# Re-layout of the output-row staging tiles (`out_rows`, `back_x`) and of the final row stores

A Trainium2 kernel in raw Bass, reviewed for correctness before it was run.

## The reference

~~~python
import math
import jax, jax.numpy as jnp
from jax import lax
import numpy as np
D_MODEL = 2048
BATCH = 1
SEQ = 512
DEPTH = 1
DEC_BATCH = 8
DEC_SEQ = 8
PAST_LEN = 4096
PAGE_SIZE = 128
CONV_DIM = D_MODEL
CONV_WIDTH = 3
GLA_HEADS = 4
GLA_DK_TOT = D_MODEL // 2
GLA_DV_TOT = D_MODEL
GLA_DK = GLA_DK_TOT // GLA_HEADS
GLA_DV = GLA_DV_TOT // GLA_HEADS
GLA_RANK = 16
GLA_TAU = 16.0
GLA_CHUNK = 64
NORM_EPS = 1e-6
SPLITS = (D_MODEL, D_MODEL, CONV_DIM, CONV_DIM, CONV_DIM, CONV_DIM,
          GLA_DK_TOT, GLA_DK_TOT, GLA_DV_TOT, GLA_DV_TOT, GLA_RANK)
IN_WIDTH = 2 * D_MODEL + 4 * CONV_DIM + 2 * GLA_DK_TOT + 2 * GLA_DV_TOT + GLA_RANK
kernel_name = "hybrid_shortconv_gla_step"
def rmsnorm(x, g):
    x32 = x.astype(jnp.float32)
    y = x32 * lax.rsqrt(jnp.mean(x32 * x32, axis=-1, keepdims=True) + NORM_EPS)
    return (y * g.astype(jnp.float32)).astype(x.dtype)
def gla_chunked(q, k, v, log_a, s0):
    B, L, H, K = q.shape
    V = v.shape[-1]
    c = math.gcd(L, GLA_CHUNK)
    n = L // c
    def blocks(t):
        return jnp.moveaxis(t.astype(jnp.float32).reshape(B, n, c, H, t.shape[-1]), 1, 0)
    mask = jnp.tril(jnp.ones((c, c), dtype=bool))[None, :, :, None, None]
    def step(S, inp):
        qc, kc, vc, ac = inp
        b = jnp.cumsum(ac, axis=1)
        diff = b[:, :, None] - b[:, None, :]
        decay = jnp.exp(jnp.where(mask, diff, -jnp.inf))
        scores = jnp.sum(qc[:, :, None] * kc[:, None, :] * decay, axis=-1)
        o_intra = jnp.einsum('btsh,bshv->bthv', scores, vc)
        o_inter = jnp.einsum('bthk,bhkv->bthv', qc * jnp.exp(b), S)
        b_last = b[:, -1]
        k_dec = kc * jnp.exp(b_last[:, None] - b)
        S_new = jnp.exp(b_last)[..., None] * S + jnp.einsum('bshk,bshv->bhkv', k_dec, vc)
        return S_new, o_intra + o_inter
    S_fin, o = lax.scan(step, s0.astype(jnp.float32), (blocks(q), blocks(k), blocks(v), blocks(log_a)))
    o = jnp.moveaxis(o, 0, 1).reshape(B, L, H, V)
    return o, S_fin
def mixer_layer(x, conv_buf, gla_state, norm_g, w_in, conv_w, w_alpha2, b_alpha,
                gla_norm_g, w_branch_a, w_branch_b, w_out):
    B, L, _ = x.shape
    h = rmsnorm(x, norm_g)
    proj = jnp.einsum('bld,dp->blp', h, w_in)
    idx = np.cumsum(SPLITS)[:-1].tolist()
    ga, gb, cB, cC, cx, cg, q, k, v, gg, lr = jnp.split(proj, idx, axis=-1)
    u = cC * cx
    u_pad = jnp.concatenate([conv_buf.astype(u.dtype), u], axis=1)
    conv = u_pad[:, 0:L] * conv_w[0]
    for j in range(1, CONV_WIDTH):
        conv = conv + u_pad[:, j:j + L] * conv_w[j]
    za = cB * conv * jax.nn.silu(cg)
    branch_a = jnp.einsum('blc,cd->bld', za, w_branch_a)
    new_buf = u_pad[:, L:]
    qh = q.reshape(B, L, GLA_HEADS, GLA_DK) * (GLA_DK ** -0.5)
    kh = k.reshape(B, L, GLA_HEADS, GLA_DK)
    vh = v.reshape(B, L, GLA_HEADS, GLA_DV)
    a_logit = (jnp.einsum('blr,rk->blk', lr, w_alpha2) + b_alpha).astype(jnp.float32)
    log_a = (jax.nn.log_sigmoid(a_logit) / GLA_TAU).reshape(B, L, GLA_HEADS, GLA_DK)
    o, S_new = gla_chunked(qh, kh, vh, log_a, gla_state)
    o = rmsnorm(o, gla_norm_g).astype(x.dtype)
    zb = o.reshape(B, L, GLA_DV_TOT) * jax.nn.silu(gg)
    branch_b = jnp.einsum('blv,vd->bld', zb, w_branch_b)
    merged = jax.nn.sigmoid(ga) * branch_a + jax.nn.sigmoid(gb) * branch_b
    x = x + jnp.einsum('bld,de->ble', merged, w_out)
    return x, new_buf, S_new
def setup_inputs(seed: int = 0) -> dict:
    key = jax.random.key(seed)
    ks = jax.random.split(key, 16)
    f32 = jnp.float32
    x_prompt = jax.random.normal(ks[0], (BATCH, SEQ, D_MODEL), f32)
    x_sample = jax.random.normal(ks[1], (DEC_BATCH, DEC_SEQ, D_MODEL), f32)
    state_conv = jax.random.normal(ks[2], (DEPTH, DEC_BATCH, CONV_WIDTH - 1, CONV_DIM), f32)
    state_gla = 0.5 * jax.random.normal(ks[3], (DEPTH, DEC_BATCH, GLA_HEADS, GLA_DK, GLA_DV), f32)
    norm_g = 1.0 + 0.02 * jax.random.normal(ks[4], (DEPTH, D_MODEL), f32)
    w_in = jax.random.normal(ks[5], (DEPTH, D_MODEL, IN_WIDTH), f32) * D_MODEL ** -0.5
    conv_w = jax.random.normal(ks[6], (DEPTH, CONV_WIDTH, CONV_DIM), f32) * CONV_WIDTH ** -0.5
    w_alpha2 = jax.random.normal(ks[7], (DEPTH, GLA_RANK, GLA_DK_TOT), f32) * GLA_RANK ** -0.5
    b_alpha = 0.01 * jax.random.normal(ks[8], (DEPTH, GLA_DK_TOT), f32)
    gla_norm_g = 1.0 + 0.02 * jax.random.normal(ks[9], (DEPTH, GLA_DV), f32)
    w_branch_a = jax.random.normal(ks[10], (DEPTH, CONV_DIM, D_MODEL), f32) * CONV_DIM ** -0.5
    w_branch_b = jax.random.normal(ks[11], (DEPTH, GLA_DV_TOT, D_MODEL), f32) * GLA_DV_TOT ** -0.5
    w_out = jax.random.normal(ks[12], (DEPTH, D_MODEL, D_MODEL), f32) * D_MODEL ** -0.5
    final_norm_g = 1.0 + 0.02 * jax.random.normal(ks[13], (D_MODEL,), f32)
    return {"x_prompt": x_prompt, "x_sample": x_sample, "state_conv": state_conv,
            "state_gla": state_gla, "norm_g": norm_g, "w_in": w_in, "conv_w": conv_w,
            "w_alpha2": w_alpha2, "b_alpha": b_alpha, "gla_norm_g": gla_norm_g,
            "w_branch_a": w_branch_a, "w_branch_b": w_branch_b, "w_out": w_out,
            "final_norm_g": final_norm_g}
def reference(x_prompt, x_sample, state_conv, state_gla, norm_g, w_in, conv_w, w_alpha2,
              b_alpha, gla_norm_g, w_branch_a, w_branch_b, w_out, final_norm_g):
    xp = x_prompt
    xs = x_sample
    Bp = x_prompt.shape[0]
    conv_p, gla_p, conv_s, gla_s = [], [], [], []
    for l in range(DEPTH):
        params = (norm_g[l], w_in[l], conv_w[l], w_alpha2[l], b_alpha[l], gla_norm_g[l],
                  w_branch_a[l], w_branch_b[l], w_out[l])
        buf0 = jnp.zeros((Bp, CONV_WIDTH - 1, CONV_DIM), xp.dtype)
        s0 = jnp.zeros((Bp, GLA_HEADS, GLA_DK, GLA_DV), jnp.float32)
        xp, bp, sp = mixer_layer(xp, buf0, s0, *params)
        xs, bs, ss = mixer_layer(xs, state_conv[l], state_gla[l], *params)
        conv_p.append(bp)
        gla_p.append(sp)
        conv_s.append(bs)
        gla_s.append(ss)
    y_prompt = rmsnorm(xp, final_norm_g)
    y_sample = rmsnorm(xs, final_norm_g)
    return (y_prompt, y_sample, jnp.stack(conv_p), jnp.stack(gla_p), jnp.stack(conv_s), jnp.stack(gla_s))
_drawn_inputs = setup_inputs
def setup_inputs(seed=0):
    import zlib
    import numpy as np
    out = dict(_drawn_inputs(seed))
    spreads = {}
    factors = {'b_alpha': 8.0, 'gla_norm_g': 8.0, 'final_norm_g': 2.773}
    for name, (base, spread) in spreads.items():
        noise = np.random.default_rng([zlib.crc32(name.encode()), seed]).standard_normal(out[name].shape)
        drawn = base * np.exp(spread * noise) if base else spread * noise
        out[name] = __import__('jax').numpy.asarray(drawn.astype(out[name].dtype))
    for name, factor in factors.items():
        out[name] = (out[name] * factor).astype(out[name].dtype)
    return out
~~~

## The kernel before

This version passed the check below.

Parts that the change does not touch are left out, as marked.

~~~python
from contextlib import ExitStack
import concourse.bass as bass
from concourse import mybir
ALU = mybir.AluOpType
ACT = mybir.ActivationFunctionType
AX_X = mybir.AxisListType.X
F32 = mybir.dt.float32
F32R = mybir.dt.float32r
U8 = mybir.dt.uint8
P = 128
EPS = 1e-6
TAU = 16.0
LEVELS = [64, 32, 16, 8, 4, 2, 1]
NLEVEL = len(LEVELS) + 1
STEPS = ["k"] * 2 + ["q"] * 2 + ["v"] * 4
NSTEP = len(STEPS)
NHALF = 2 * NSTEP
GATE_UNITS = 8
AT_LOGITS = 0
AT_MASKS = 3
AT_KD = (7, 8)
AT_KEYS = 10
AT_LEVEL = (8, 9, 10, 11, 12, 13, 14, 15)
AT_V = (10, 12, 14, 16)
AT_SEQ = (18, 19, 20, 21, 22, 23, 24, 25)
AT_CHUNK = (17, 18, 19, 20, 26)
AT_MEAN = (18, 19, 20, 22, 28)
PRODUCTS = ("a11 b11", "s1 t1", "s2 t2", "a12 b21", "s3 t3", "s4 b22", "a22 t4")
NPROD = len(PRODUCTS)
STORED = ("b11", "t3", "b21", "b22", "t1", "t2", "t4")
RING = 3
SOURCE = ("a11", "a21", "a11", "a12", "a21", "a12", "a22")
SLOTS = (("y11", 0, 1, "y21", 2, "y22", 3),
# ... lines 34 to 36 left out
AHEAD = ((4, 6), (4, 6))
SPLITS = ({-35: 4, -21: 6, -4: 0, 4: 1, 6: 2, 8: 3, 10: 5},
          {-35: 4, -21: 6, -4: 0, 4: 1, 6: 2, 8: 3, 10: 5})
FIRST = [(kind, m) for m in range(8) for kind in ("c", "x", "b", "g")]
FIRST += [("o", m) for m in range(8)]
FIRST += [("ga", m) for m in range(GATE_UNITS // 2, 8)] + [("gb", m) for m in range(8)]
PAIRS_G, PAIRS_B, PAIRS_O = len(FIRST), 8, 8
U_X = 4 * 8
PAIR_A, PAIR_B, PAIR_C = PAIRS_G, PAIRS_G + PAIRS_B, PAIRS_G + 2 * PAIRS_B
NPAIR = PAIR_C + PAIRS_O
A_PAIRS = (1, 2, 3, 4, 5, 6, 7, 0)
MADE = 3
WAY = {2: 3, 1: 4, 5: 5, 3: 6, 6: 7}
SPLIT_WAY = (4, 2)
C_HI = ((2, 0, 3, 7), (4, 1, 0, 7), (5, 0, 7, 8), (6, 1, 7, 8), (6, 2, 7, 8), (8, 3, 0, 8), (8, 4, 7, 8), (10, 5, 0, 8),
        (11, 6, 0, 8))
C_LO = ((2, 0, 3, 7), (4, 1, 0, 7), (5, 0, 7, 8), (6, 1, 7, 8), (7, 2, 7, 8), (8, 3, 0, 8), (9, 4, 7, 8), (10, 5, 0, 8),
        (11, 6, 0, 8))
PLACES, AWAY = 3, 5
SLOTS_S = 4
NG = NPAIR * NPROD
LAST_ORDER = (0, 1, 2, 4, 5, 3, 6)
def hybrid_kernel(nc, x_prompt, x_sample, state_conv, state_gla, norm_g, w_in, conv_w, w_alpha2,
                  b_alpha, gla_norm_g, w_branch_a, w_branch_b, w_out, final_norm_g,
                  const_f32,
                  y_prompt, y_sample, new_conv_prompt, new_gla_prompt, new_conv_sample, new_gla_sample):
    D = x_prompt.shape[2]
    TP = x_prompt.shape[1]
    NS, LS = x_sample.shape[0], x_sample.shape[1]
    TS = NS * LS
    T = TP + TS
    H, DK, DV = state_gla.shape[2:]
    RANK = w_alpha2.shape[1]
    KT = D // P
    NT = TP // P
    KK, VV = DK // P, DV // P
    CH = KT // H
    UNIT = KT * P
    LR_LO = 32
    G_S = TP // 2
    KH = KT // 2
    SCALED_BY_DVE, SCALED_BY_ACT = (3, 0, 1), (4, 2)
    HALF = T // 2
    LAST = T - P
    S0 = P - TS
    NB = NT + NS
# ... lines 83 to 96 left out
    zt_d = nc.dram_tensor("zt_d", [2, NPROD, P, KH, HALF], F32, kind="Internal").ap()
    zs_d = nc.dram_tensor("zs_d", [2, len(AHEAD[1]), 2, P, KH, HALF], F32, kind="Internal").ap()
    o_d = nc.dram_tensor("o_d", [KT, P, T], F32, kind="Internal").ap()
    c_d = nc.dram_tensor("c_d", [P, KT * 2 * NS + 64], F32, kind="Internal").ap()
    gate_d = nc.dram_tensor("gate_d", [2, KT, P, T], F32, kind="Internal").ap()
    ma_d = nc.dram_tensor("ma_d", [KT, P, T], F32, kind="Internal").ap()
    zw_d = nc.dram_tensor("zw_d", [len(WAY) - 1, P, KH, HALF], F32, kind="Internal").ap()
    zp_d = nc.dram_tensor("zp_d", [len(SPLIT_WAY), 2, P, KH, HALF], F32, kind="Internal").ap()
    rows_d = nc.dram_tensor("rows_d", [AWAY, P, (NT + 1) * 2 * P], F32, kind="Internal").ap()
    ctx = ExitStack()
    with ctx:
# ... lines 108 to 110 left out
        ctx.enter_context(nc.sbuf_tensor("arena", [P, arena_bytes // 4], F32))
        size = {F32: 4, F32R: 4, U8: 1}
        cursor = {"at": base}
        def put(name, shape, dt):
            t = nc.alloc_sbuf_tensor_at(name, shape, dt, offset=cursor["at"])
            n = size[dt]
            for s in shape[1:]:
# ... lines 118 to 125 left out
        HU = KH * P
        def piece(name, at, dt=F32):
            return nc.alloc_sbuf_tensor_at(name, [P, HU], dt, offset=at)
        piece_of = {"a11": [piece("pa11_0", raw_at[1]), piece("pa11_1", hi_at[1] + HU * 4)],
                    "a22": [piece("pa22_0", raw_at[1] + HU * 4), piece("pa22_1", raw_at[0] + HU * 4)],
# ... lines 131 to 137 left out
        gate_tile = put("gate_tile", [P, 2, T], F32)
        state_3 = nc.alloc_sbuf_tensor_at("state_3", [P, KK, DV], F32, offset=gate_at)
        assert KK * DV <= 2 * T
        conv_state = nc.alloc_sbuf_tensor_at("conv_state", [P, KT, 2 * NS], F32, offset=gate_at)
        mix_at = cursor["at"]
        mix_tile = put("mix_tile", [P, 2, T], F32)
        u_row = nc.alloc_sbuf_tensor_at("u_row", [P, 2, TP + 2], F32, offset=mix_at)
        stat = put("stat", [P, 64], F32)
        eps = put("eps", [P, 1], F32)
        v2_at = cursor["at"]
        v2 = put("v2", [P, 2, DV], F32R)
        q_state = nc.alloc_sbuf_tensor_at("q_state", [P, DV], F32, offset=v2_at)
        nsq = put("nsq", [P, P], F32)
        pair = put("pair", [P, TS], F32)
        e5, v_2, v_3, e1 = (nc.alloc_sbuf_tensor_at(f"part{n}", [P, HALF], F32, offset=v2_at + n * HALF * 4)
                            for n in range(4))
        assert v2_at + 4 * HALF * 4 <= cursor["at"]
        square_c = nc.alloc_sbuf_tensor_at("square_c", [P, 3 * P], F32, offset=v2_at)
        parts = put("parts", [P, (PAIRS_O + 1) * (NT + 1)], F32)
        y_at = cursor["at"]
        act_y = put("act_y", [P, KT, 2, T], F32R)
        y_end = cursor["at"]
        y_f32 = nc.alloc_sbuf_tensor_at("y_f32", [P, KT, 2, T], F32, offset=y_at)
        g_at = cursor["at"]
        act_x = put("act_x", [P, 4, 2, KH, HALF], F32R)
        x_f32 = nc.alloc_sbuf_tensor_at("x_f32", [P, 4, 2, KH, HALF], F32, offset=g_at)
        QUARTER = 2 * KH * HALF * 4
        arena_end = base + arena_bytes
        assert cursor["at"] <= arena_end, cursor["at"] - arena_end
        OUT_N = (NT + 1) * 2 * P
        out_rows = nc.alloc_sbuf_tensor_at("out_rows", [P, PLACES, OUT_N + 2 * P], F32, offset=g_at + 2 * QUARTER)
        back_y = nc.alloc_sbuf_tensor_at("back_y", [P, PLACES, NT + 1, T], F32,
                                         offset=y_at + (KH * 2 * T + HALF) * 4)
        back_x = nc.alloc_sbuf_tensor_at("back_x", [P, AWAY - PLACES, NT + 1, 2 * P], F32,
                                         offset=g_at + 3 * QUARTER)
        assert PLACES * (OUT_N + 2 * P) * 4 <= QUARTER and SLOTS[3][0:2] == ("y22", 3)
        gate_r = nc.alloc_sbuf_tensor_at("gate_r", [P, 2, T], F32R, offset=gate_at)
        mix_r = nc.alloc_sbuf_tensor_at("mix_r", [P, 2, T], F32R, offset=mix_at)
        cursor["at"] = g_at
        x_rows = put("x_rows", [P, NT + 1, D], F32)
        vec_rows = put("vec_rows", [P, P], F32)
        conv_rows = put("conv_rows", [2 * NS, D], F32)
        g_rows = put("g_rows", [P, D], F32)
        staging_end = cursor["at"]
        cursor["at"] = g_at
        cum = put("cum", [P, KK, T], F32)
        dec = put("dec", [P, KK, T], F32)
        qk = put("qk", [P, 2, KK, T], F32)
        assert cursor["at"] == g_at + QUARTER
        LR_ROWS = (0, 32, 64, 96)
        LR_END = LR_ROWS[-1] + RANK
        lr_at = cursor["at"]
        lr_t = put("lr_t", [P, T], F32)
        lr_r = nc.alloc_sbuf_tensor_at("lr_r", [P, T], F32R, offset=lr_at)
        reset = put("reset", [P, T], F32)
        masks = put("masks", [P, NLEVEL, P], U8)
# ... lines 194 to 197 left out
        q_pad = put("q_pad", [P, 2, KK, 2, TS // 2], F32)
        assert cursor["at"] == g_at + 2 * QUARTER
        states = put("states", [P, SLOTS_S - 1, KK, DV], F32)
        kd_rows = put("kd_rows", [P, NT, DK], F32)
        kd_one_at = cursor["at"]
        kd_one = put("kd_one", [P, DK], F32R)
        sq_s = nc.alloc_sbuf_tensor_at("sq_s", [P, VV * TS], F32, offset=kd_one_at)
        assert VV * TS <= DK
        ssq = put("ssq", [P, P], F32)
        rstd = put("rstd", [P, P], F32)
        assert cursor["at"] == g_at + 3 * QUARTER
        v_rows = put("v_rows", [P, NT + 1, DV], F32)
        assert cursor["at"] >= staging_end
# ... lines 211 to 217 left out
        assert cursor["at"] <= arena_end, cursor["at"] - arena_end
        u_smp = nc.alloc_sbuf_tensor_at("u_smp", [P, 2, NS, LS + 2], F32, offset=g_at + 4 * QUARTER)
        assert g_at + 4 * QUARTER + 2 * NS * (LS + 2) * 4 <= arena_end
        square_b = nc.alloc_sbuf_tensor_at("square_b", [P, 2 * P], F32, offset=g_at + 4 * QUARTER)
        assert g_at + 4 * QUARTER + 2 * P * 4 <= arena_end
        mask_stage = mix_tile[:, :, :].rearrange("p a t -> p (a t)")[:, 0:NLEVEL * P]
        def spare(k):
# ... lines 225 to 229 left out
        acc = [ctx.enter_context(nc.psum_tensor(f"acc{n}", [P, 1024], F32)) for n in range(2)]
        bank = ctx.enter_context(nc.psum_tensor("bank", [P, 4, 512], F32))
# ... lines 232 to 237 left out
        NVEC = cgla + VV
        G4 = 4
        NXT = (NT + 1) * (KT // G4)
        S = {}
        def sem(name):
            S[name] = ctx.enter_context(nc.semaphore(name))
# ... lines 244 to 277 left out
        PER_BUF = {"a11": 2, "a22": 2, "a21": 1, "a12": 1}
# ... lines 279 to 299 left out
        START = 1
        block = ctx.enter_context(nc.Block())
        U_BODY = 1
        U_O = U_BODY + H * NSTEP + GATE_UNITS
        NH = 2 * (U_O - 1)
        NCH = NT + 1
        EARLY, LATE = range(NT - 1, NT + 1), range(0, NT - 1)
# ... lines 307 to 320 left out
        def state_of(j):
            n = j % SLOTS_S
            return states[:, n, :, :] if n < SLOTS_S - 1 else state_3[:, :, :]
        def wait_turn(eng, s, value):
            eng.wait_ge(s, value)
            eng.sem_inc(passed, 1)
        def load_unit(sp, u, src, par):
            if u >= 2:
                wait_turn(sp, lo_ready, u - 1 + START)
            k, c = src.shape[1], src.shape[2]
            sp.dma_start(raw[par][:, :].rearrange("p (k c) -> p k c", k=k), src).then_inc(raw_in[par], 16)
        def round_hi(act, u, par, turns):
            act.wait_ge(raw_in[par], 16 * turns)
# ... lines 334 to 342 left out
        PASSES = ((0, 0), (0, 1), (1, 0))
# ... lines 344 to 350 left out
        def aheads(f):
            return sum(len(AHEAD[n]) for n in range(f + 1))
        def split_count(f, p):
            return 4 + NPROD * f + list(SPLITS[f].values()).index(p) + 1
# ... lines 355 to 394 left out
        GATES_A = 16 * (PAIRS_B + 1)
# ... lines 396 to 398 left out
            return y_f32[:, KH + n, 0, HALF:T]
        def made_at(m, p):
            if p == 0 or m == PAIRS_B - 1:
                return raw_slice(p, m)
            if p in WAY:
                return way(WAY[p])
            return mix_tile[:, 0, HALF:T]
        def high_at(p):
            return gate_r[:, 0, HALF:T] if p == 4 else gate_r[:, 1, 0:HALF]
        def low_at(p):
            return mix_r[:, 0, HALF:T] if p == 4 else mix_r[:, 1, 0:HALF]
        def c_split(order, p):
            return 4 + 2 * NPROD + MADE + max(n for n, c in enumerate(order) if c[1] == p) + 1
        def landed(p):
            return 16 * (2 + 2 * (p in AHEAD[0]) + 1 + (p in SPLIT_WAY or p == 1))
        def place(m):
            return (m + 1) % PLACES
        def rows_of(m, tiles, n0=0, n1=2):
            ap = out_rows[:, place(m), 0:OUT_N].rearrange("p (t c) -> p t c", c=2 * P)
            return ap[:, tiles[0]:tiles[-1] + 1, n0 * P:n1 * P]
        def parts_of_row(t):
            return ((0, back_y[:, :, t, 0:2 * P]), (PLACES * 2 * P, back_x[:, :, t, :]),
                    (AWAY * 2 * P, out_rows[:, :, t * 2 * P:(t + 1) * 2 * P]))
        def store_rows(eng, t, scaled, before, done):
            r0 = S0 if t == NT else 0
            to = ys_rows if t == NT else y_prompt[0, t * P:(t + 1) * P, :]
            for n, (c, part) in enumerate(parts_of_row(t)):
                eng.wait_ge(scaled, 3 * before + n + 1)
                w = part.shape[1] * 2 * P
                eng.dma_start(to[:, c:c + w].rearrange("t (q c) -> t q c", c=2 * P), part[r0:P]).then_inc(done, 16)
        @block.sync
        def _(sp):
            sp.dma_start(ident[:, :], const_f32[:, 0:P]).then_inc(ident_in, 16)
            sp.dma_start(g_rows[0:1, :], norm_g[0:1, :]).then_inc(g_in, 16)
            sp.dma_start(x_rows[:, 0, :], x_prompt[0, 0:P, :]).then_inc(x_in[0], 16)
            for t in range(1, NT):
                sp.dma_start(x_rows[:, t, :], x_prompt[0, t * P:(t + 1) * P, :]).then_inc(x_in[t], 16)
                if t == 2:
                    sp.wait_ge(zeroed, 1)
                    sp.dma_start(raw[0][:, :].rearrange("p (k c) -> p k c", k=KT)[:, :, 0:RANK],
                                 w_in_k[:, :, c_lr:c_lr + RANK]).then_inc(raw_in[0], 16)
            sp.dma_start(x_rows[0:TS, NT, :], xs_rows).then_inc(x_in[NT], 16)
            def unit_src(u):
                i, s = divmod(u - U_BODY, NSTEP)
                if i == H:
                    return w_in_k[:, :, c_ga + s * P:c_ga + (s + 1) * P]
                n = s - STEPS.index(STEPS[s])
                c = {"k": c_k + i * DK, "q": c_q + i * DK, "v": c_v + i * DV}[STEPS[s]] + n * P
# ... lines 447 to 449 left out
            def load_piece(u, name):
                half = (name in ("a12", "a22")) * 1
                c = tiles_of(u)[name in ("a21", "a22")] * P
                if u < PAIR_A:
                    c += {"c": c_cc, "x": c_cx, "b": c_cb, "g": c_cg, "o": c_gg, "ga": c_ga, "gb": c_gb}[FIRST[u][0]]
                    src = w_in_h[half][:, :, c:c + P]
                else:
                    src = (w_a_h, w_b_h, w_o_h)[phase_of(u) - 1][half][:, :, c:c + P]
                sp.dma_start(piece_of[name][u % 2][:, :].rearrange("p (k c) -> p k c", k=KH), src
                             ).then_inc(piece_in[name][u % 2], 16)
            def load_operand(f, p):
# ... lines 461 to 516 left out
            for t in SCALED_BY_DVE:
                store_rows(sp, t, y_dve, SCALED_BY_DVE.index(t), y_out_sp)
            sp.wait_ge(y_out_sp, 16 * 3 * len(SCALED_BY_DVE))
        @block.gpsimd
        def _(pool):
# ... lines 522 to 537 left out
            def load_w2(i):
                for r0 in LR_ROWS:
                    pool.dma_start(w2_rows[r0:r0 + RANK, :], w_alpha2[0, :, i * DK:(i + 1) * DK]).then_inc(w2_in, 16)
            nc.gpsimd.memset(w2_rows[:, :], 0.0).then_inc(zeroed, 1)
            pool.wait_ge(zeroed, 2)
# ... lines 543 to 684 left out
            def load_quarter(m, n, j):
                cols = slice(j * HALF, (j + 1) * HALF)
                pool.dma_start(gate_tile[:, n, cols], gate_d[1, 2 * m + n][:, cols]).then_inc(gate_in[n], 16)
                pool.dma_start(mix_tile[:, n, cols], ma_d[2 * m + n][:, cols]).then_inc(ma_in[n], 16)
            for n in range(2):
                pool.wait_ge(ma_out[n], 16 * (PAIRS_B - 1))
# ... lines 691 to 702 left out
                pool.dma_start(zp_d[0, 0, :, m, :], high_at(4).bitcast(F32)).then_inc(t3_out, 16)
                pool.dma_start(zp_d[0, 1, :, m, :], low_at(4).bitcast(F32)).then_inc(t3_out, 16)
                pool.wait_ge(c_made, 2 * m + 2)
                pool.dma_start(zw_d[2:4, :, m, :].rearrange("q p t -> p q t"), y_f32[:, KH + 6:KH + 8, 0, HALF:T]
                               ).then_inc(way_out, 16)
                pool.wait_ge(t_lo, 2 * m + 2)
                pool.dma_start(zp_d[1, 0, :, m, :], high_at(2).bitcast(F32)).then_inc(t2_out, 16)
                pool.dma_start(zp_d[1, 1, :, m, :], low_at(2).bitcast(F32)).then_inc(t2_out, 16)
                for n in range(2):
                    pool.wait_ge(gate_in[n], GATES_A + 32 * m + 16)
                    pool.wait_ge(ma_in[n], 32 * m + 16)
                    pool.wait_ge((t3_out, t2_out)[n], 32 * (m + 1))
                    load_quarter(m + 1, n, 1 - n)
            def load_rows(m):
                cols = slice(m * 2 * P, (m + 1) * 2 * P)
                at = rows_of(m, range(NT + 1))
                for dst, src in ((at[:, 0:NT, :], x_prompt[0].rearrange("(t p) c -> p t c", p=P)[:, :, cols]),
                                 (at[0:S0, NT, :], x_prompt[0, LAST:TP, cols]), (at[S0:P, NT, :], xs_rows[:, cols]),
                                 (out_rows[:, place(m), OUT_N:], final_norm_g[cols].partition_broadcast(P))):
                    pool.dma_start(dst, src).then_inc(x_row_in[place(m)], 16)
            for m in range(PAIRS_O):
                pool.wait_ge(prod_done, NPROD * (PAIR_C + m - 1) + (3 if m else NPROD + 5))
                if m >= PLACES:
                    pool.wait_ge(away_out, 16 * (m - PLACES + 1))
                load_rows(m)
                if 2 <= m < AWAY + 2:
                    pool.wait_ge(weighted, m - 1)
                    pool.dma_start(rows_d[m - 2], out_rows[:, place(m - 2), 0:OUT_N]).then_inc(away_out, 16)
            pool.wait_ge(away_out, 16 * AWAY)
            pool.wait_ge(prod_done, NPROD * (NPAIR - 1) + 1)
            for m in range(PLACES):
                pool.dma_start(back_y[:, m, :, 0:2 * P], rows_d[m].rearrange("p (t c) -> p t c", c=2 * P)
                               ).then_inc(back_in, 16)
            pool.wait_ge(prod_done, NPROD * (NPAIR - 1) + 2)
            for m in range(PLACES, AWAY):
                pool.dma_start(back_x[:, m - PLACES, :, :], rows_d[m].rearrange("p (t c) -> p t c", c=2 * P)
                               ).then_inc(back_in, 16)
            for t in SCALED_BY_ACT:
                store_rows(pool, t, y_act, SCALED_BY_ACT.index(t), y_out)
            pool.wait_ge(y_out, 16 * 3 * len(SCALED_BY_ACT))
        MID = TP // 2
        PAIRED = NT // 2
        def block_of(c):
            return c if c < PAIRED else PAIRED + NT - 1 - c
        def half_parts(j):
            left = HALF - MID
            if j == 0:
                return (slice(0, MID), slice(0, MID)), (slice(MID, HALF), slice(TP - 1, TP - 1 - left, -1))
            return (slice(0, TP - HALF), slice(TP - 1 - left, MID - 1, -1)), (slice(TP - HALF, HALF), slice(TP, T))
        def queries(tokens, l, turned=False):
            if l == len(LEVELS):
                return tokens
            B = LEVELS[l]
            first = 0 if turned else B
            return tokens.rearrange("p (c n) -> p c n", n=2 * B)[:, :, first:first + B]
        def of_both(tile, l, keys, ref=False):
            B = LEVELS[l]
            at = (0 if keys else MID) + ((B - 1 if keys else B) if ref else 0)
            first = tile[:, at:at + 1]
            return bass.AP(tensor=first.tensor, offset=first.offset,
                           ap=[list(first.ap[0]), [2 * B, MID // (2 * B)],
                               [(MID + 1 if ref else MID + B) if keys else -(MID + 1) if ref else B - MID, 2],
                               [0 if ref else 1, B]])
        def blocks_of(tile, l, keys):
            B = LEVELS[l]
            return tile[:, 0 if keys else MID:MID if keys else TP].rearrange("p (c h n) -> p c h n", h=2, n=B)
        def row_blocks(g):
            W = TS // 2
# ... lines 771 to 786 left out
        def _(act):
            A = nc.scalar.activation
            def row_squares(t):
# ... lines 790 to 793 left out
                A(w_lo[1][0:n, :], x_rows[0:n, t, :], ACT.Square,
                  accum_out=stat[0:n, t:t + 1]).then_inc(sq_done, 1)
            def row_roots(first, last):
                act.wait_ge(sq_done, last + 1)
                A(stat[:, 16 + first:17 + last], stat[:, first:last + 1], ACT.Sqrt, bias=eps[:, :], scale=1.0 / D
                  ).then_inc(rms_in, 1)
            def row_root(t):
# ... lines 801 to 824 left out
            def split_hi(g):
                u, p = g // NPROD, product_at(g)
                src = source_of(g)
                if p in (0, 3, 6):
                    act.wait_ge(piece_in[src][u % 2], 16 * (u // PER_BUF[src] + 1))
                else:
                    act.wait_ge(w_sum, sums_before(g))
                if g >= RING:
                    act.wait_ge(prod_done, g - RING + 1)
                A(ring_hi[g % RING][:, :], piece_of[src][u % 2][:, :], ACT.Copy).then_inc(part_hi, 1)
            def save_half(v):
                (i, n), j = divmod(v // 2, NSTEP), v % 2
                cols = slice(j * HALF, (j + 1) * HALF)
                act.wait_ge(half_done, v + 1)
                src = half_bank[v % 2][:, 0:HALF]
                if i == H:
                    if j == 0:
                        if n:
                            act.wait_ge(extra_out, 16 * n)
                        else:
                            act.wait_ge(v_turned, VV * H)
                    A(mix_tile[:, 1, cols], src, ACT.Sigmoid).then_inc(half_saved, 1)
                elif n < 4:
                    if i and n + j == 0:
# ... lines 849 to 864 left out
            def chunk_outputs(i, c):
# ... lines 866 to 874 left out
                if c % 2 and 2 * i + c // 2:
                    act.wait_ge(o_out[1], 16 * (2 * i + c // 2))
                A(o_c[:, c % 2, :, :], ap, ACT.Copy).then_inc(chunk_sq, 1)
            def root(h, i, c):
                w = P if c < NT else TS
# ... lines 880 to 917 left out
            def level_exp(i, l):
                act.wait_ge(lvl_diff, i * len(LEVELS) + l + 1)
                B = LEVELS[l]
                for half, sign in ((0, -1), (1, 1)):
# ... lines 922 to 1002 left out
            save_half(NH - 1)
            def save(u, b, dst, p):
                act.wait_ge(prod_done, end_of(u, p))
                A(dst[:, :], psum_of(u)[b], ACT.Copy).then_inc(part_saved, 1)
            def gate(u, n, j, c):
                dst = mix[u % 2][:, n, j * HALF:(j + 1) * HALF]
                if c is None:
                    act.wait_ge(prod_done, NPROD * u + NPROD)
                    A(dst, psum_of(u)[1], ACT.Sigmoid, scale=-1.0).then_inc(c21_act, 1)
                else:
                    act.wait_ge(c, u + 1)
                    A(dst, dst, ACT.Sigmoid, scale=-1.0 if n else 1.0).then_inc(act_self, 1)
            def sigmoid(u, k, n, src):
                z = closed_before(u)
                if k < 3:
# ... lines 1018 to 1020 left out
                if 4 * z + k >= 2:
                    act.wait_ge(sig_read, 4 * z + k - 1)
                A(sig[:, k % 2, :], src, ACT.Sigmoid, scale=-1.0 if n else 1.0).then_inc(sig_set, 1)
            def save_tails(r):
                act.wait_ge(tail_turned, r + 1)
# ... lines 1026 to 1034 left out
            def rest_hi(n):
# ... lines 1036 to 1046 left out
                if k1 == KH and p:
                    act.wait_ge(c_made, 2 * PAIRS_B - (0 if p in (3, 6) else 1))
                A(slot_of(SLOTS[3][p], 0)[:, k0:k1, :], src, ACT.Copy).then_inc(x_hi, 1)
            def squares(m, tiles, n0, n1, group, count):
                act.wait_ge(squared, count)
                junk = mix[(PAIR_C + min(m, PAIRS_O - 2)) % 2][:, :, :].rearrange("p a t -> p (a t)")
# ... lines 1053 to 1062 left out
            for u in range(NPAIR):
                kind = kind_of(u)
                last = kind_of(u - 1) if u else "branch"
                for p in range(NPROD):
# ... lines 1067 to 1128 left out
                    if u > PAIR_C and p == (5 if u < NPAIR - 1 else 4):
                        act.wait_ge(out_sum, 2 * (u - PAIR_C))
                        squares(u - 1 - PAIR_C, range(NT + 1), 0, 2, u - 1 - PAIR_C, u - 1 - PAIR_C)
            def root_out(tiles, count):
                act.wait_ge(mean_sq, count)
                A(stat[:, 16 + tiles[0]:16 + tiles[-1] + 1], stat[:, 8 + tiles[0]:8 + tiles[-1] + 1], ACT.Sqrt
                  ).then_inc(rms_out, 1)
            def scale_row(t, count):
                act.wait_ge(y_rstd, count)
                act.wait_ge(weighted, PAIRS_O - 1 + count)
                if count == 1:
                    act.wait_ge(back_in, 16 * AWAY)
                for n, (_, part) in enumerate(parts_of_row(t)):
                    if n == 1 and count == 1:
                        save_c21(NPAIR - 1)
                    A(part, part, ACT.Copy, scale=stat[:, 24 + t:25 + t]).then_inc(y_act, 1)
            L = PAIRS_O - 1
            act.wait_ge(out_sum, 2 * L + 1)
# ... lines 1147 to 1154 left out
        def _(pe):
# ... lines 1156 to 1179 left out
            WARM = (10, 8, 8, 8, 0)
            CODE_AT = 4
# ... lines 1182 to 1241 left out
            def level(i, l):
# ... lines 1243 to 1246 left out
                if l < len(LEVELS):
                    pe.wait_ge(lvl_ready, i * len(LEVELS) + l + 1)
                    for a in range(PAIRED):
                        for kk in range(KK):
# ... lines 1251 to 1504 left out
        def _(dve):
            V = nc.vector
# ... lines 1507 to 1638 left out
            def level_diff(i, l):
                if l == 0:
                    dve.wait_ge(kd_turned, 2 * i + 1)
                B = LEVELS[l]
# ... lines 1643 to 1653 left out
            def level_mult(i, l):
                B = LEVELS[l]
                if l == 0:
                    dve.wait_ge(half_saved, NHALF * i + 8)
                dve.wait_ge(lvl_exp, i * len(LEVELS) + l + 1)
                for kk in range(KK):
                    for keys in (True, False):
# ... lines 1661 to 2104 left out
            def rest_lo(n):
                _, p, k0, k1 = C_LO[n]
                slot = SLOTS[3][p]
                src = slot_of(slot, 1, True)[:, k0:k1, :]
                if p == 0 and k1 == KH:
                    src = e1[:, :].rearrange("p (k t) -> p k t", k=1)
                dve.wait_ge(x_hi, 4 + 2 * NPROD + MADE + [c[1:] for c in C_HI].index(C_LO[n][1:]) + 1)
                V.tensor_tensor(slot_of(slot, 1)[:, k0:k1, :], src, slot_of(slot, 0)[:, k0:k1, :].bitcast(F32),
                                ALU.subtract).then_inc(x_lo, 1)
            def out_pair(u, p):
# ... lines 2115 to 2117 left out
                n, j, a, b, read = terms(u, p)
                dst = quarter(mix[u % 2], n, j)
                if p == (3 if u < NPAIR - 1 else 4) and m >= 2:
                    dve.wait_ge(out_turned, 2 * m - 2)
                    dve.wait_ge(squared, m - 1)
                parts_ready(u, p)
                if n:
                    V.scalar_tensor_tensor(out=dst, in0=a, scalar=-1.0, in1=b, op0=ALU.mult, op1=ALU.subtract
                                           ).then_inc(read, 1)
                else:
                    V.tensor_tensor(dst, a, b, ALU.add).then_inc(read, 1)
            def add_rows(m, n):
                if n == 0:
                    dve.wait_ge(x_row_in[place(m)], 64 * (m // PLACES + 1))
                dve.wait_ge(out_turned, 2 * m + n + 1)
                dst = rows_of(m, range(NT + 1), n, n + 1)
                V.tensor_tensor(dst, dst, acc[1][:, 0:(NT + 1) * P].rearrange("p (t c) -> p t c", c=P), ALU.add
                                ).then_inc(out_sum, 1)
            L = PAIRS_O - 1
            def add_last(tiles, n0, n1, src, count):
                dve.wait_ge(out_turned, count)
                dst = rows_of(L, tiles, n0, n1)
                return V.tensor_tensor(dst, dst, src.rearrange("p (t c) -> p t c", t=len(tiles)), ALU.add
                                       ).then_inc(out_sum, 1)
            def of_tiles(at, tiles):
                return stat[:, at + tiles[0]:at + tiles[-1] + 1]
            def means(tiles, groups, count):
                dve.wait_ge(squared, count)
                sums = parts[:, 0:groups * (NT + 1)].rearrange("p (m t) -> p t m", t=NT + 1)
                link(V.tensor_reduce(of_tiles(0, tiles), sums[:, tiles[0]:tiles[-1] + 1, :], AX_X, ALU.add))
                V.tensor_scalar(of_tiles(8, tiles), of_tiles(0, tiles), 1.0 / D, EPS, ALU.mult, ALU.add
                                ).then_inc(mean_sq, 1)
            def weight(m, tiles, count):
                dve.wait_ge(squared, count)
                dst = rows_of(m, tiles)
                g = out_rows[:, place(m), OUT_N:].rearrange("p (o c) -> p o c", o=1).to_broadcast([P, len(tiles), 2 * P])
                V.tensor_tensor(dst, dst, g, ALU.mult).then_inc(weighted, 1)
            first = {"c": conv_c, "x": conv_x, "b": conv_b, "g": close_add, "o": close_add, "ga": gates, "gb": gates}
            dve.wait_ge(half_saved, NH)
            V.memset(u_row[:, :, 0:2], 0.0)
            for u in range(NPAIR):
                kind = kind_of(u)
                last = kind_of(u - 1) if u else "branch"
                for p in range(NPROD):
                    g = u * NPROD + p
                    v, q = (u, product_at(g - 1)) if p else (u - 1, NPROD - 1)
                    if g and q >= 3:
                        stage = (branch_a, branch_b, out_pair)[phase_of(v) - 1] if v >= PAIR_A else first[FIRST[v][0]]
                        stage(v, q)
                    if g and g + 3 < NG and product_at(g + 3) in (1, 2, 4, 5):
                        add_pieces(g + 3)
                    if g + 2 < NG:
                        split_lo(g + 2)
                    if g == 0:
# ... lines 2172 to 2185 left out
                    if kind in ("g", "o") and p >= 5:
                        close_mult(u, p - 2)
                    if last in ("g", "o") and p < 2:
                        close_mult(u - 1, p + 5)
                    if last in ("g", "o") and p == 1:
                        close_sums(u - 1)
                    for h, start in ((1, PAIR_A), (2, PAIR_B)):
# ... lines 2193 to 2211 left out
                    if u == NPAIR - 1 and p == 5:
                        dve.wait_ge(x_row_in[place(L)], 64 * (L // PLACES + 1))
                        add_last(EARLY, 0, 2, acc[1][:, 0:4 * P], 2 * L + 1)
                    if m >= 0 and p == (6 if u < NPAIR - 1 else 5):
                        weight(m, range(NT + 1), m + 1)
                    if u == NPAIR - 1 and p == 5:
                        means(EARLY, PAIRS_O, L + 1)
            def roots(tiles, count):
                dve.wait_ge(rms_out, count)
                refined(of_tiles(16, tiles), of_tiles(8, tiles), None, of_tiles(24, tiles), of_tiles(32, tiles))
                dve.sem_inc(y_rstd, 1)
            def scale_row(t, count):
                dve.wait_ge(weighted, L + count)
                inverse = stat[:, 24 + t:25 + t]
                for n, (_, part) in enumerate(parts_of_row(t)):
                    at = place(L) if n == 2 else part.shape[1]
                    ins = V.tensor_scalar(part[:, 0:at], part[:, 0:at], inverse, None, ALU.mult)
                    if n == 2:
                        last = part[:, at, :]
                        ins = V.scalar_tensor_tensor(out=last, in0=last, scalar=inverse, in1=out_rows[:, at, OUT_N:],
                                                     op0=ALU.mult, op1=ALU.mult)
                    ins.then_inc(y_dve, 1)
            def last_squares():
                rows = rows_of(L, LATE, 1, 2)
                junk = square_c[:, :].rearrange("p (t c) -> p t c", c=P)
                dve.wait_ge(out_sum, 2 * L + 3)
                link(V.tensor_tensor(junk, rows, rows, ALU.mult))
                g = (L + 1) * (NT + 1) + LATE[0]
                link(V.tensor_reduce(parts[:, g:g + len(LATE)], junk, AX_X, ALU.add))
            weight(L, [SCALED_BY_ACT[0]], L + 1)
            roots(EARLY, 1)
            dve.wait_ge(back_in, 16 * AWAY)
            add_last(LATE, 0, 1, acc[1][:, 4 * P:7 * P], 2 * L + 2)
            scale_row(SCALED_BY_DVE[0], 1)
            add_last(LATE, 1, 2, bank[:, 0, 0:3 * P], 2 * L + 3)
            last_squares()
            means(LATE, PAIRS_O + 1, L + 2)
            weight(L, [SCALED_BY_ACT[1]], L + 2)
# ... lines 2250 to 2252 left out
_INS = ["x_prompt", "x_sample", "state_conv", "state_gla", "norm_g", "w_in", "conv_w", "w_alpha2", "b_alpha",
        "gla_norm_g", "w_branch_a", "w_branch_b", "w_out", "final_norm_g"]
def _constants(tp, ns, ls):
    import numpy as np
# ... lines 2257 to 2268 left out
def kernel(**inputs):
# ... lines 2270 to 2275 left out
    for name in _INS:
        a = _np.ascontiguousarray(inputs[name])
        arrays[f"in_{name}"] = a
        args.append(nc.dram_tensor(f"in_{name}", a.shape, _mybir.dt.from_np(a.dtype), kind="ExternalInput").ap())
# ... lines 2280 to 2283 left out
    args.append(nc.dram_tensor("in_const_f32", a.shape, _mybir.dt.float32, kind="ExternalInput").ap())
# ... lines 2285 to 2287 left out
    for n, shape in enumerate(outs):
        args.append(nc.dram_tensor(f"out_{n}", shape, _mybir.dt.float32, kind="ExternalOutput").ap())
    hybrid_kernel(nc, *args)
    res = _run(nc, [arrays], core_ids=[0])
    return tuple(res.results[0][f"out_{n}"] for n in range(len(outs)))
~~~

## The change

The last phase keeps three column pairs of output rows in `out_rows` and brings five others back into `back_y` and `back_x` before the final scaling. The change puts the row tile outside and the place inside, so that the columns of one row tile lie side by side in `out_rows` and in `back_x`. Two of the three final stores of a row tile then become one contiguous run per partition, 3072 and 2048 bytes, instead of 1024-byte pieces. The final norm weights move to the extra tile index `NT + 1`.

~~~diff
--- before.py
+++ after.py
@@ -164,12 +164,12 @@
         QUARTER = 2 * KH * HALF * 4
         arena_end = base + arena_bytes
         assert cursor["at"] <= arena_end, cursor["at"] - arena_end
         OUT_N = (NT + 1) * 2 * P
-        out_rows = nc.alloc_sbuf_tensor_at("out_rows", [P, PLACES, OUT_N + 2 * P], F32, offset=g_at + 2 * QUARTER)
+        out_rows = nc.alloc_sbuf_tensor_at("out_rows", [P, NT + 2, PLACES, 2 * P], F32, offset=g_at + 2 * QUARTER)
         back_y = nc.alloc_sbuf_tensor_at("back_y", [P, PLACES, NT + 1, T], F32,
                                          offset=y_at + (KH * 2 * T + HALF) * 4)
-        back_x = nc.alloc_sbuf_tensor_at("back_x", [P, AWAY - PLACES, NT + 1, 2 * P], F32,
+        back_x = nc.alloc_sbuf_tensor_at("back_x", [P, NT + 1, AWAY - PLACES, 2 * P], F32,
                                          offset=g_at + 3 * QUARTER)
         assert PLACES * (OUT_N + 2 * P) * 4 <= QUARTER and SLOTS[3][0:2] == ("y22", 3)
         gate_r = nc.alloc_sbuf_tensor_at("gate_r", [P, 2, T], F32R, offset=gate_at)
         mix_r = nc.alloc_sbuf_tensor_at("mix_r", [P, 2, T], F32R, offset=mix_at)
@@ -413,20 +413,24 @@
             return 16 * (2 + 2 * (p in AHEAD[0]) + 1 + (p in SPLIT_WAY or p == 1))
         def place(m):
             return (m + 1) % PLACES
         def rows_of(m, tiles, n0=0, n1=2):
-            ap = out_rows[:, place(m), 0:OUT_N].rearrange("p (t c) -> p t c", c=2 * P)
-            return ap[:, tiles[0]:tiles[-1] + 1, n0 * P:n1 * P]
+            return out_rows[:, tiles[0]:tiles[-1] + 1, place(m), n0 * P:n1 * P]
         def parts_of_row(t):
-            return ((0, back_y[:, :, t, 0:2 * P]), (PLACES * 2 * P, back_x[:, :, t, :]),
-                    (AWAY * 2 * P, out_rows[:, :, t * 2 * P:(t + 1) * 2 * P]))
+            return ((0, back_y[:, :, t, 0:2 * P]), (PLACES * 2 * P, back_x[:, t, :, :]),
+                    (AWAY * 2 * P, out_rows[:, t, :, :]))
         def store_rows(eng, t, scaled, before, done):
             r0 = S0 if t == NT else 0
             to = ys_rows if t == NT else y_prompt[0, t * P:(t + 1) * P, :]
             for n, (c, part) in enumerate(parts_of_row(t)):
                 eng.wait_ge(scaled, 3 * before + n + 1)
                 w = part.shape[1] * 2 * P
-                eng.dma_start(to[:, c:c + w].rearrange("t (q c) -> t q c", c=2 * P), part[r0:P]).then_inc(done, 16)
+                dst, src = to[:, c:c + w], part[r0:P]
+                if n:
+                    src = src.rearrange("t q c -> t (q c)")
+                else:
+                    dst = dst.rearrange("t (q c) -> t q c", c=2 * P)
+                eng.dma_start(dst, src).then_inc(done, 16)
         @block.sync
         def _(sp):
             sp.dma_start(ident[:, :], const_f32[:, 0:P]).then_inc(ident_in, 16)
             sp.dma_start(g_rows[0:1, :], norm_g[0:1, :]).then_inc(g_in, 16)
@@ -717,26 +721,27 @@
                 cols = slice(m * 2 * P, (m + 1) * 2 * P)
                 at = rows_of(m, range(NT + 1))
                 for dst, src in ((at[:, 0:NT, :], x_prompt[0].rearrange("(t p) c -> p t c", p=P)[:, :, cols]),
                                  (at[0:S0, NT, :], x_prompt[0, LAST:TP, cols]), (at[S0:P, NT, :], xs_rows[:, cols]),
-                                 (out_rows[:, place(m), OUT_N:], final_norm_g[cols].partition_broadcast(P))):
+                                 (out_rows[:, NT + 1, place(m), :], final_norm_g[cols].partition_broadcast(P))):
                     pool.dma_start(dst, src).then_inc(x_row_in[place(m)], 16)
             for m in range(PAIRS_O):
                 pool.wait_ge(prod_done, NPROD * (PAIR_C + m - 1) + (3 if m else NPROD + 5))
                 if m >= PLACES:
                     pool.wait_ge(away_out, 16 * (m - PLACES + 1))
                 load_rows(m)
                 if 2 <= m < AWAY + 2:
                     pool.wait_ge(weighted, m - 1)
-                    pool.dma_start(rows_d[m - 2], out_rows[:, place(m - 2), 0:OUT_N]).then_inc(away_out, 16)
+                    pool.dma_start(rows_d[m - 2].rearrange("p (t c) -> p t c", c=2 * P),
+                                   rows_of(m - 2, range(NT + 1))).then_inc(away_out, 16)
             pool.wait_ge(away_out, 16 * AWAY)
             pool.wait_ge(prod_done, NPROD * (NPAIR - 1) + 1)
             for m in range(PLACES):
                 pool.dma_start(back_y[:, m, :, 0:2 * P], rows_d[m].rearrange("p (t c) -> p t c", c=2 * P)
                                ).then_inc(back_in, 16)
             pool.wait_ge(prod_done, NPROD * (NPAIR - 1) + 2)
             for m in range(PLACES, AWAY):
-                pool.dma_start(back_x[:, m - PLACES, :, :], rows_d[m].rearrange("p (t c) -> p t c", c=2 * P)
+                pool.dma_start(back_x[:, :, m - PLACES, :], rows_d[m].rearrange("p (t c) -> p t c", c=2 * P)
                                ).then_inc(back_in, 16)
             for t in SCALED_BY_ACT:
                 store_rows(pool, t, y_act, SCALED_BY_ACT.index(t), y_out)
             pool.wait_ge(y_out, 16 * 3 * len(SCALED_BY_ACT))
@@ -2149,9 +2154,9 @@
                                 ).then_inc(mean_sq, 1)
             def weight(m, tiles, count):
                 dve.wait_ge(squared, count)
                 dst = rows_of(m, tiles)
-                g = out_rows[:, place(m), OUT_N:].rearrange("p (o c) -> p o c", o=1).to_broadcast([P, len(tiles), 2 * P])
+                g = out_rows[:, NT + 1:NT + 2, place(m), :].to_broadcast([P, len(tiles), 2 * P])
                 V.tensor_tensor(dst, dst, g, ALU.mult).then_inc(weighted, 1)
             first = {"c": conv_c, "x": conv_x, "b": conv_b, "g": close_add, "o": close_add, "ga": gates, "gb": gates}
             dve.wait_ge(half_saved, NH)
             V.memset(u_row[:, :, 0:2], 0.0)
@@ -2227,9 +2232,9 @@
                     at = place(L) if n == 2 else part.shape[1]
                     ins = V.tensor_scalar(part[:, 0:at], part[:, 0:at], inverse, None, ALU.mult)
                     if n == 2:
                         last = part[:, at, :]
-                        ins = V.scalar_tensor_tensor(out=last, in0=last, scalar=inverse, in1=out_rows[:, at, OUT_N:],
+                        ins = V.scalar_tensor_tensor(out=last, in0=last, scalar=inverse, in1=out_rows[:, NT + 1, at, :],
                                                      op0=ALU.mult, op1=ALU.mult)
                     ins.then_inc(y_dve, 1)
             def last_squares():
                 rows = rows_of(L, LATE, 1, 2)
~~~

## The check

The check is the build for the chip, then a run in the instruction-level simulator with its race detector on. The run must end, and the outputs must be finite and agree with the reference within bounds. The ways it can end:

A. it passes
B. a data race: two accesses to the same memory (SBUF, PSUM or DRAM) that nothing orders, a PSUM bank conflict among them
C. a semaphore race: a wait that different increments can meet, or an increment or clear that is not ordered with a wait and can change what the wait sees
D. deadlock or hang: instructions wait on each other for ever, whether the build finds the cycle, the simulator stops, or the run times out
E. NaN or inf turns up in an output or on the way
F. wrong values: finite, but they differ from the reference by more than the check allows
G. a read of memory that was never written or still holds another tile's data, or an access out of bounds
H. the build refuses the kernel: no space, an operand or instruction that the hardware rules do not allow, or a check of the builder such as low-precision accumulation
I. the chip stops the program with an error

## The review, before the run

Numbers used: P=128, NT=4, T=576, HALF=288, KH=8, PLACES=3, AWAY=5. QUARTER is 2·8·288·4 = 18432 bytes.

**Extent and aliasing.** The old `out_rows` held 3·1536 = 4608 floats. The new one holds 6·3·256 = 4608, which is exactly one quarter. `back_x` stays at 2·5·256 floats from the same offset. The outer footprints do not change.

What changes is when each byte is first touched. `load_rows(0)` fills place 1, which used to be the middle third and now spreads over the whole quarter. Place 0 used to be first written at m=2. A late user of the first third of quarter 2 would therefore now collide, and this place deserves the least trust.

- `SLOTS[0]` is y11,0,1,y21,2,y22,3, which leaves y12 free. The asserted `SLOTS[3][0:2] == ("y22", 3)` fits a chain in which each phase shifts by one slot.
- Under that chain, quarter 2 holds product 6 of the second branch phase and is the free slot of the output phase.
- Product 6 ends at `prod_done` = NPROD·PAIR_C. The first load waits for `NPROD * (PAIR_C + m - 1) + NPROD + 5`, five products later. The whole quarter is free by then.
- `back_x` covers the same bytes of quarter 3 after the same wait, product 1 of the last pair. `back_y` is untouched.

**Reuse of places.** The new layout is a one-to-one remap of (place, tile, column), so accesses that were disjoint stay disjoint.
- `load_rows(m)` waits for `away_out` 16·(m−2), which is the store of pair m−3 from the same place.
- That store waits for `weighted` ≥ its count, and `weight` waits for `squared`.
- The norm row of a place is overwritten only after the same chain.

Interleaved strided tiles could trip a detector that compares bounding ranges. The old row accesses `out_rows[:, :, t*2P:...]` already interleaved between ACT and DVE and passed.

**Semaphores.** No DMA or increment is added or removed. `load_rows` still makes four DMAs, hence 64 per use. `store_rows` makes three, `back_in` gets 16·5, and `y_dve`/`y_act` get three per row.

**Shapes.**
- `rows_of` still returns [P, tiles, cols], now with tile step 768. `add_rows`, `add_last`, `last_squares` and `weight` take it as 3-D.
- `weight`: `out_rows[:, NT + 1:NT + 2, place(m), :]` is [P,1,256] before the broadcast, as before.
- The away store has [P,5,256] on both sides. The return into `back_x[:, :, m - PLACES, :]` is also [P,5,256].
- `store_rows`: for n=1 and n=2 the place step is 256 over 256 contiguous floats, so `t q c -> t (q c)` merges to 512 and 768 columns, equal to `w`. For n=0 the step in `back_y` is (NT+1)·T, and the code keeps the split form there.
- DVE `scale_row`: `part` is [P,3,256], `at = place(7)` = 2, and `in1=out_rows[:, NT + 1, at, :]` is [P,256].

**Column order.** Pairs 5, 6 and 7 sit in places 0, 1 and 2, so row t of `out_rows` is columns 1280 to 2047. Pairs 3 and 4 sit in `back_x` 0 and 1, columns 768 to 1279. Both match the offsets in `parts_of_row`.

**Uninitialised reads.** Tiles 0 to 3 are loaded whole. Tile 4 is loaded as rows 0:64 and 64:128. Tile 5 gets the broadcast norm weights. Every cell that is read has been written.

**Hardware rules.** Partitions still come from dim 0, and the later steps stay inside the tensor's row. Operands are fp32 and aligned. The Pool DMAs of [128,5,256] match shapes the kernel already used for `back_y`.

**Numerics.** The operations and their order are unchanged.

**Residual doubt.** Part of ACT's `squares` is not shown. Its `tiles, n0, n1` arguments suggest `rows_of`, whose shape is kept. A direct old-style index there, or a merge over several tiles, would break.

Chances: A 92%, B 3%, C 0.5%, D 0.5%, E 0.5%, F 1.5%, G 0.5%, H 1.3%, I 0.2%.

Forecast: A

## The result

The version passed the check. It also gave the right result on a Trainium2 chip.

## Which parts matter

Each of these was run through the same check:

- the change without its part at lines 428 to 721 (from `eng.dma_start(to[:, c:c + w].rearrange("t (q c) -> t q c", c=2 * P), p`) of the kernel before: was refused by the build ("IndexError: slice (Some(1280), None, None) for dimension 2 is out of range [0, 3] for [128, 6, 3, 256] /   line 2290, in kernel: hybrid_kernel(nc, *args) /   line 519, in hybrid_kernel: @block.gpsimd")
- the change without its part at lines 730 to 730 (from `pool.dma_start(rows_d[m - 2], out_rows[:, place(m - 2), 0:OUT_N]).then`) of the kernel before: was refused by the build ("IndexError: slice (Some(0), Some(1280), None) for dimension 2 is out of range [0, 3] for [128, 6, 3, 256] /   line 2294, in kernel: hybrid_kernel(nc, *args) /   line 524, in hybrid_kernel: @block.gpsimd")
- the change without its part at lines 738 to 738 (from `pool.dma_start(back_x[:, m - PLACES, :, :], rows_d[m].rearrange("p (t `) of the kernel before: was refused by the build ("AssertionError: in_.size() = 163840, out.size() = 65536 in_.shape = (128, 5, 256), out.shape = (128, 2, 256) /   line 2295, in kernel: hybrid_kernel(nc, *args) /   line 524, in hybrid_kernel: @block.gpsimd")

## Why

The change maps the cells (place, tile, column) of `out_rows` one to one to addresses inside the same bytes. The old tile held 3·(1280+256) = 4608 floats per partition, and the new one holds 6·3·256 = 4608. `back_x` keeps 2·5·256 floats at the same offset. No semaphore, count or arithmetic step is altered, and because the map is one to one, cells that were disjoint stay disjoint.

**First touch of the quarter.** `load_rows(0)` fills place 1. That was one contiguous third, and is now 256 floats in every 768 across the quarter. The trip waits for `NPROD * (PAIR_C + m - 1) + (3 if m else NPROD + 5)`. At m = 0 this is `prod_done` 7·PAIR_C + 5, five products into the output phase. The full run with the race detector passed, so in that run no unordered access met the wider footprint. The tenant of the quarter just before the output rows is not named in the printed lines. A shorter wait, which might have left some of the quarter in use, is not run.

**Reuse of a place.** Pair m−3 used the place that `load_rows(m)` refills. The load waits for `away_out` 16·(m−2), which counts the stores of pairs 0 to m−3. Each store waits for `weighted`, m−1 at trip m, which is the count after pair m−2 is weighted. That covers the norm row as well, because `weight` reads it before it increments. Trip 7 waits for 80, all five away stores.

**Neighbours in flight.** A load into one place may now interleave by address with the DVE's work on another place. The bytes remain apart, and the passing run shows the detector accepts it.

**Column order.** `place(m)` is (m+1)%3, so pairs 5, 6 and 7 lie in places 0, 1 and 2. `out_rows[:, t, :, :]` is therefore columns 1280 to 2047 in order, as the offset `AWAY * 2 * P` says. Pairs 3 and 4 lie in `back_x` 0 and 1, columns 768 to 1279. Swapping two places here would keep every shape and give wrong values; that is not run.

**The merge in the stores.** For n = 1 and n = 2 the place step is 256 over runs of 256, so `t q c -> t (q c)` describes 512 and 768 contiguous floats, equal to `w`. In `back_y` the place step is (NT+1)·T = 2880, and the code keeps the split form on the DRAM side instead. Merging that part too is not run.

**Parts left out.** Three partial versions were all refused by the build.
- Without the part from the stores to `load_rows`, the slice from 1280 fell outside [0, 3] of [128, 6, 3, 256]. That matches the old norm-weight index `out_rows[:, place(m), OUT_N:]`.
- Without the away-store part, the old `0:OUT_N` failed in the same way.
- Without the `back_x` load part, the sizes were 163840 against 65536, five tiles against two places.

These runs show that the declarations and those index sites must change together, and that the build sees the mismatch. They do not separate the store merge from the norm-weight load, because one part holds both. They do not try `weight`, `scale_row`, `rows_of` or `parts_of_row` alone. Whether the longer runs made the stores faster is not shown.

## On a chip

The version also gave the right result on a Trainium2 chip, so the simulator's pass is confirmed there for that run; other inputs and the speed remain open, with nothing shown on them. The Trainium skill's SBUF page says that later steps of an access pattern stay in the partition and can run past the tensor's row. By the printed code, every new pattern on `out_rows` or `back_x` stays within its 4608 or 2560 floats.

## The review in hindsight

The forecast was right. The deciding step was to treat the new layout as "a one-to-one remap of (place, tile, column)" in an unchanged footprint, and then to look for what such a remap can still alter. Its main finding was a change in time: place 1's load now reaches across the quarter at m = 0. The review weighed it against the wait in `load_rows`. It also checked the column order through `place(m)` with numbers.

One link was weaker than the conclusion drawn from it, "The whole quarter is free by then." The step "Under that chain, quarter 2 holds product 6 of the second branch phase and is the free slot of the output phase" comes from a pattern continued from `SLOTS[0]` and one assertion about `SLOTS[3]`, not from printed entries for those phases. The passing run agrees that the quarter is free by then, but does not prove that account of its tenant.

The doubt about an old-style index in ACT's `squares` was reasonable, and the pass closes it. The left-out runs show that old indices at two sites of `out_rows` would have been refused by the build.

## What to carry to other kernels

When the axes of a staging tile are reordered, check that the map of cells is one to one in the same bytes, then ask which access now touches bytes earlier than before and whether its wait covers them. Change every index site together: here old indices or shapes left at three places were each refused by the build. Before merging two axes for a DMA, compare the outer step with the inner run, and check by hand the order of equal-sized slots, since a swap keeps every shape.
